# A change to a kernel

A Trainium2 kernel in raw Bass. Each change is traced through the code before it is run; then its result is given, and at the end why.

## The inputs

From the reference program:

~~~python
D_MODEL = 1024
BATCH = 1
SEQ = 256
DEPTH = 2
DEC_BATCH = 1
DEC_SEQ = 256
PAST_LEN = 128
GRID_W = 64
Q_BLOCK = 128
HEAD_DIM = 64
EPS = 1e-6
A_HEADS = 8
A_KV_HEADS = 2
A_GROUP = A_HEADS // A_KV_HEADS
A_WIDTH = A_HEADS * HEAD_DIM
A_KV_WIDTH = A_KV_HEADS * HEAD_DIM
ROT_FREQS = HEAD_DIM // 4
ROPE_THETA = 10000.0
B_HEADS = 4
B_V_DIM = 2 * HEAD_DIM
B_QK_WIDTH = B_HEADS * 2 * HEAD_DIM
B_WIDTH = B_HEADS * B_V_DIM
N_BRANCHES = 2
IN_COLS = A_WIDTH + 2 * A_KV_WIDTH + 2 * B_QK_WIDTH + B_WIDTH + N_BRANCHES * D_MODEL
REL_BUCKETS = 32
REL_MAX_DIST = 128
N_EXPERTS = 16
N_GROUPS = 4
EXPERTS_PER_GROUP = N_EXPERTS // N_GROUPS
TOP_K = 2
D_FF_EXPERT = 512
kernel_name = 'hybrid_gqa_diffattn_grouped_moe_encoder'
_drawn_inputs = setup_inputs
def setup_inputs(seed: int = 0) -> dict:
    key = jax.random.key(seed)
    ks = jax.random.split(key, 32)
    f32 = jnp.float32
    def nrm(k, shape, scale):
        return jax.random.normal(k, shape, f32) * scale
    return {
        'x_prompt': nrm(ks[0], (BATCH, SEQ, D_MODEL), 1.0),
        'x_sample': nrm(ks[1], (DEC_BATCH, DEC_SEQ, D_MODEL), 1.0),
        'c_prompt': nrm(ks[2], (BATCH, D_MODEL), 1.0),
        'c_sample': nrm(ks[3], (DEC_BATCH, D_MODEL), 1.0),
        'w_ada': nrm(ks[4], (DEPTH, D_MODEL, 6 * D_MODEL), 0.5 * D_MODEL ** -0.5),
        'b_ada': nrm(ks[5], (DEPTH, 6 * D_MODEL), 0.02),
        'norm_attn': 1.0 + nrm(ks[6], (DEPTH, D_MODEL), 0.02),
        'norm_ffn': 1.0 + nrm(ks[7], (DEPTH, D_MODEL), 0.02),
        'w_in': nrm(ks[8], (DEPTH, D_MODEL, IN_COLS), D_MODEL ** -0.5),
        'q_norm_a': 1.0 + nrm(ks[9], (DEPTH, HEAD_DIM), 0.02),
        'k_norm_a': 1.0 + nrm(ks[10], (DEPTH, HEAD_DIM), 0.02),
        'lambda_q1': nrm(ks[11], (DEPTH, HEAD_DIM), 0.1),
        'lambda_k1': nrm(ks[12], (DEPTH, HEAD_DIM), 0.1),
        'lambda_q2': nrm(ks[13], (DEPTH, HEAD_DIM), 0.1),
        'lambda_k2': nrm(ks[14], (DEPTH, HEAD_DIM), 0.1),
        'subln_b': 1.0 + nrm(ks[15], (DEPTH, B_V_DIM), 0.02),
        'rel_bias': nrm(ks[16], (REL_BUCKETS, B_HEADS), 0.5),
        'w_branch_a': nrm(ks[17], (DEPTH, A_WIDTH, D_MODEL), A_WIDTH ** -0.5),
        'w_branch_b': nrm(ks[18], (DEPTH, B_WIDTH, D_MODEL), B_WIDTH ** -0.5),
        'w_out': nrm(ks[19], (DEPTH, D_MODEL, D_MODEL), D_MODEL ** -0.5),
        'w_router': nrm(ks[20], (D_MODEL, N_EXPERTS), D_MODEL ** -0.5),
        'router_bias': nrm(ks[21], (N_EXPERTS,), 0.01),
        'w_gate': nrm(ks[22], (DEPTH, N_EXPERTS, D_MODEL, D_FF_EXPERT), D_MODEL ** -0.5),
        'w_up': nrm(ks[23], (DEPTH, N_EXPERTS, D_MODEL, D_FF_EXPERT), D_MODEL ** -0.5),
        'w_down': nrm(ks[24], (DEPTH, N_EXPERTS, D_FF_EXPERT, D_MODEL), D_FF_EXPERT ** -0.5),
        'final_norm': 1.0 + nrm(ks[25], (D_MODEL,), 0.02),
    }
def setup_inputs(seed=0):
    import zlib
    import numpy as np
    out = dict(_drawn_inputs(seed))
    spreads = {}
    factors = {'norm_attn': 3.598,
     'q_norm_a': 8.0,
     'k_norm_a': 5.418,
     'lambda_q1': 3.363,
     'lambda_k1': 3.605,
     'lambda_q2': 3.302,
     'lambda_k2': 3.561,
     'subln_b': 3.761,
     'final_norm': 2.797}
    for name, (base, spread) in spreads.items():
        noise = np.random.default_rng([zlib.crc32(name.encode()), seed]).standard_normal(out[name].shape)
        drawn = base * np.exp(spread * noise) if base else spread * noise
        out[name] = __import__('jax').numpy.asarray(drawn.astype(out[name].dtype))
    for name, factor in factors.items():
        out[name] = (out[name] * factor).astype(out[name].dtype)
    return out
~~~

## The kernel

This version passes the check below. Parts that the changes do not touch are left out, as marked.

~~~python
import math
from contextlib import ExitStack
import numpy as np
import concourse.bass as bass
from concourse import mybir
F32 = mybir.dt.float32
F32R = mybir.dt.float32r
I32 = mybir.dt.int32
ALU = mybir.AluOpType
ACT = mybir.ActivationFunctionType
AX = mybir.AxisListType.X
P = 128
D = 1024
KC = D // P
SEQ = 256
GROUPS = 2
TOK = SEQ * GROUPS
TT = TOK // P
DEPTH = 2
HD = 64
A_HEADS = 8
A_GROUP = 4
B_HEADS = 4
# ... lines 24 to 26 left out
NE = 16
# ... lines 28 to 33 left out
MC = MODS * KC
# ... lines 35 to 51 left out
ADA_FIRST = 2 * KC // 4
ADA_ROUND = 4
# ... lines 54 to 173 left out
    for half in range(2):
        for gate, y in (("ga", "ya"), ("gb", "yb")):
# ... lines 176 to 209 left out
def psum_uses(keys):
    turn, count, out = {}, [0] * 8, {}
    for key, ring in keys:
        k = turn.get(ring, 0)
        turn[ring] = k + 1
        bank = ring[k % len(ring)]
# ... lines 216 to 226 left out
def layer_uses(layer):
    for what, i in first_steps(layer):
# ... lines 229 to 259 left out
    for what, i in merge_order():
        gate, y, j = steps[i]
# ... lines 262 to 277 stand in the diff
def final_uses():
    for g in range(GROUPS):
        for half in range(2):
            yield ("gate_row", g, half), (0, 1, 4, 5)
# ... lines 282 to 288 stand in the diff
    layer_count = layer_uses_of[DEPTH - 1][1]
# ... lines 290 to 292 left out
    with ctx:
        def sb(name, shape, dt=F32):
            return ctx.enter_context(nc.sbuf_tensor(name, shape, dt))
# ... lines 296 to 301 stand in the diff
            ring = [under.enter_context(nc.sbuf_tensor(f"ring{s}", [P, 4096], F32)) for s in range(RING)]
            hT = under.enter_context(nc.sbuf_tensor("hT", [P, KC, TOK], F32))
        w_lo = [sb(f"w_lo{s}", [P, 4096], F32R) for s in range(4)]
        w_hi = sb("w_hi", [P, W_BUFS, KC, P], F32R)
        x_hi = sb("x_hi", [P, KC, TOK], F32R)
        x_lo = sb("x_lo", [P, KC, TOK], F32R)
        xT = sb("xT", [P, KC, TOK])
        bias = sb("bias", [P, B_HEADS, 2, SEQ])
# ... lines 310 to 312 left out
            zone = under.enter_context(nc.sbuf_tensor("zone", [P, 13 * 1024], F32))
# ... lines 314 to 316 left out
        def part(at, n):
            return z[:, at:at + n]
# ... lines 319 to 328 left out
        mT = part(4096, 4096).rearrange("p (c t) -> p c t", c=KC)
# ... lines 330 to 337 left out
        rows_tok = part(0, 4096).rearrange("p (t d) -> p t d", t=TT)
# ... lines 339 to 359 left out
        with ExitStack() as under:
            tmp = under.enter_context(nc.sbuf_tensor("tmp", [P, 2, TOK], F32))
# ... lines 362 to 366 left out
        rstd = sb("rstd", [P, TOK])
# ... lines 368 to 373 left out
        mod = sb("mod", [P, MC, GROUPS])
        mul1 = sb("mul1", [P, 2, KC, GROUPS])
        w_rout = sb("w_rout", [P, KC, NE])
        rb = sb("rb", [P, NE])
        lam_s = part(10264, 6 * DEPTH).rearrange("p (i v l) -> p i v l", i=3, v=2)
        eps = sb("eps", [P, 1])
        warm = sb("warm", [P, 1])
# ... lines 381 to 386 left out
        sc = part(10240, 64).rearrange("p (t e) -> p t e", t=TT)
        biased = part(10304, 64).rearrange("p (t e) -> p t e", t=TT)
        small = part(10368, 160).rearrange("p (i e) -> p i e", i=10)
# ... lines 390 to 398 stand in the diff
        order_in = part(12064, 64)
        first_two = part(12128, 64)
        gw = sb("gw", [P, 2, TT])
        in_first = tmp[:, 1, :].rearrange("p (t n) -> p t n", t=TT)
# ... lines 403 to 420 left out
        bank = [ctx.enter_context(nc.psum_tensor(f"bank{b}", [P, 512], F32)) for b in range(8)]
        def K(name, rows=P):
# ... lines 423 to 432 stand in the diff
        S = {n: sem(n) for n in names}
        full = [sem(f"full{b}") for b in range(8)]
        free = [sem(f"free{b}") for b in range(8)]
        layer_sems = list(S.values()) + full + free
        landed = [sem(f"landed{s}") for s in range(RING)]
        used = [sem(f"used{s}") for s in range(RING)]
# ... lines 439 to 444 stand in the diff
        go = sem("go")
        planned = sem("planned")
        sp_passed = sem("sp_passed")
        passed = sem("passed")
# ... lines 449 to 467 left out
        in_pool = sem("in_pool")
# ... lines 469 to 492 left out
        class Own:
            def __init__(self, eng, handle):
                self.eng, self.handle, self.n = eng, handle, 0
            def step(self, ins):
                ins.then_inc(self.handle, 1)
                self.n += 1
            def last(self):
                self.eng.wait_ge(self.handle, self.n)
            def upto(self, n):
                self.eng.wait_ge(self.handle, n)
        def wait_full(eng, use, key):
            b, n = use[key]
            eng.wait_ge(full[b], n + 1)
            return bank[b]
        def freed(ins, use, key):
            ins.then_inc(free[use[key][0]], 1)
        def pairs_of(eng):
            eng.wait_ge(S["plan_ready"], 1)
# ... lines 511 to 513 left out
        def pairs_until(eng, layer):
            eng.wait_ge(planned, layer + 1)
            return eng.value_load(plan_i[0:1, 1:2], min_val=0, max_val=(DEPTH - 1) * MAX_TILES // 2)
        def wait_landed(eng, layer, b):
            s = SLOT[b]
            all_parts = sum(PARTS.get(x, 1) for x in BLOCKS if SLOT[x] == s)
            parts = sum(PARTS.get(x, 1) for x in BLOCKS if SLOT[x] == s and TURN[x] <= TURN[b])
            eng.wait_ge(landed[s], layer * (16 * all_parts) + 16 * parts)
# ... lines 522 to 532 stand in the diff
                dst = ring[SLOT[b]][:, :]
                if b.startswith("ada"):
# ... lines 535 to 623 left out
        def _(pe):
            mm = nc.tensor.matmul
            def take(use, key):
                b, n = use[key]
                if n:
                    pe.wait_ge(free[b], n)
                return bank[b]
            def done(use, key, ins):
                ins.then_inc(full[use[key][0]], 1)
            def keep_warm(out, n):
                for _ in range(n):
                    mm(out[:, 0:2 * P], K("ident"), const[:, 0:2 * P], start=True, stop=True)
# ... lines 636 to 676 left out
            def ada_rows(layer, i):
# ... lines 678 to 682 left out
                first, last = (i - nth, i - nth + ADA_ROUND - 1) if i >= ADA_FIRST else (i, i)
# ... lines 684 to 701 left out
                    ins = nc.tensor.transpose(ps[:, q * P:(q + 1) * P], tmp[:, nth % 2, q * P:(q + 1) * P], K("ident"))
# ... lines 703 to 736 left out
                    ins = nc.tensor.transpose(ps[:, at:at + P], got[0][:, t, c * P:(c + 1) * P], K("ident"))
# ... lines 738 to 763 left out
            for layer in range(DEPTH):
# ... lines 765 to 784 left out
                for q in QKV_ORDER:
# ... lines 786 to 790 left out
                            ins = nc.tensor.transpose(ps[:, t * P:(t + 1) * P], vaT[:, t * P:(t + 1) * P], K("ident"))
# ... lines 792 to 802 left out
                    elif q.startswith("vb"):
# ... lines 804 to 809 left out
                        for k in range(KC):
                            tok = slice(t * P, (t + 1) * P)
# ... lines 812 to 898 left out
                for what, n in merge_order():
                    gate, y, j = steps[n]
                    if what == "turn_b":
                        ps = take(layer_use, ("turn_b", n))
                        pe.wait_ge(S["ob_ready"], n + 1)
                        for t in range(TT):
                            ins = nc.tensor.transpose(ps[:, t * P:(t + 1) * P], qbT[:, n, t * P:(t + 1) * P], K("ident"))
# ... lines 906 to 911 stand in the diff
                            nc.tensor.drain().then_inc(used[SLOT[b]], 1)
                        continue
                    if j == 0:
                        pe.wait_ge(S["o_lo_ready"], 4 if gate == "ga" else 8)
                    ps = take(layer_use, (y, j))
# ... lines 917 to 920 left out
                    done(layer_use, (y, j), ins)
                nc.tensor.drain().then_inc(used[SLOT["bra"]], 1)
                nc.tensor.drain().then_inc(used[SLOT["brb"]], 1)
                for j in range(KC):
                    b = f"wo{j // 4}"
                    in_group(("out", j), OUT_GROUPS + j, first=(j == 0), before=KC)
# ... lines 927 to 950 stand in the diff
                for t in range(TT):
# ... lines 952 to 964 stand in the diff
                    for m in range(2 * TT):
                        ins = mm(ps[:, 0:MAX_TILES], at_place[:, m, :], in_tile[:, m, :], start=(m == 0),
                                 stop=(m == 2 * TT - 1))
                    done(layer_use, "map", ins)
                ps = take(layer_use, "ranks")
                pe.wait_ge(S["pick_ready"], 1)
                width = (TT + 1) * NE
                mm(ps[:, 0:width], K("tri"), picked, start=True, stop=False)
# ... lines 973 to 981 stand in the diff
                        if c == MAP_AT:
                            row_map()
                        for t in range(TT):
                            ins = mm(bank[4 + half][:, (c % 4) * P:(c % 4 + 1) * P], rows_tok[:, t, c * P:(c + 1) * P],
                                     in_first[:, t, :], start=(t == 0), stop=(t == TT - 1))
                    ins.then_inc((S["first_half"], xgT_done)[half], 1)
# ... lines 988 to 996 left out
                        ins = nc.tensor.transpose(bank[6][:, f * P:(f + 1) * P], act_rows[:, f * P:(f + 1) * P], K("ident"))
# ... lines 998 to 1010 left out
                def down(par, q, at):
# ... lines 1012 to 1014 left out
                    for k in range(FC // 2):
                        f = q[1] * (FC // 2) + k
                        for half in range(2):
                            cols = slice(half * 512, half * 512 + 512)
# ... lines 1019 to 1023 left out
                def gate(n, par, h, at, buffers=part_hi):
# ... lines 1025 to 1029 left out
                def expert(p, par, last=False):
                    n = (before + p) * 2 + par
                    ends_here = last and par == 1
                    first = 2 + 6 * par
# ... lines 1034 to 1088 left out
        def _(act):
            af = nc.scalar.activation
# ... lines 1091 to 1113 left out
            for t in range(TT):
                act.wait_ge(in_x[t], 16)
                af(x_square, got[0][:, t, :], ACT.Square, accum_out=x_rms[:, 0, t:t + 1]).then_inc(x_mean, 1)
# ... lines 1117 to 1119 left out
            af(cs[:, :, cs_at:cs_at + GROUPS].rearrange("p k g -> p g k"), cg[:, :, :], ACT.Silu).then_inc(silu_done, 1)
            af(x_rms[:, 1, :], x_rms[:, 0, :], ACT.Sqrt, bias=eps[:, 0:1], scale=1.0 / D).then_inc(x_mean, 1)
            def x_factors():
                act.wait_ge(x_rstd, 1)
                act.wait_ge(in_const, 16)
                for t in range(TT):
                    af(x_diag[:, t, :], K("ident"), ACT.Identity, scale=x_rms[:, 0, t:t + 1]).then_inc(x_diag_ready, 1)
                act.wait_ge(set_dve, 1)
                af(lam_s[0:1, 1, :, :], lam_s[0:1, 0, :, :], ACT.Exp).then_inc(set_act, 1)
            def rel_bias_rows(first, last):
                for h in range(first, last):
                    ps = wait_full(act, layer_use, ("bias", h))
# ... lines 1132 to 1136 left out
            def group_square(g, c):
                b, n = layer_use[("turned", g, c // 2)]
                act.wait_ge(free[b], n + 1)
                tok = slice(g * SEQ, (g + 1) * SEQ)
                af(hT[:, c, tok], xT[:, c, tok], ACT.Square).then_inc(S["sq_ready"], 1)
            def group_root(g):
# ... lines 1143 to 1152 stand in the diff
                    wait_full(act, layer_use, group_key(n - W_BUFS))
                if c == 0 or n == QKV_GROUPS - 4:
                    wait_landed(act, layer, b)
                    nc.scalar.sem_inc(passed, 1)
                nc.scalar.copy(w_hi[:, n % W_BUFS, :, :], group_view(ring[SLOT[b]], b, c)).then_inc(S["w_hi_ready"], 1)
# ... lines 1158 to 1161 left out
            def norm_split(layer):
                for what in SPLIT_ORDER[layer]:
# ... lines 1164 to 1170 left out
                    if layer == 0 and what in ("x0", "x4"):
                        act.wait_ge(S["mod_ready"], 1 + c // 4)
# ... lines 1173 to 1176 left out
                    act.wait_ge(S["xn_ready"], c + 1)
                    for g in range(GROUPS):
                        tok = slice(g * SEQ, (g + 1) * SEQ)
                        h = hT[:, c, tok]
                        if c in SCALE_DVE:
                            ins = af(x_hi[:, c, tok], h, ACT.Identity, bias=mod[:, c, g:g + 1])
                        else:
                            ins = af(h, h, ACT.Identity, bias=mod[:, c, g:g + 1], scale=mul1[:, 0, c, g:g + 1])
                    if c not in SCALE_DVE:
                        ins.then_inc(S["h_ready_a"], 1)
# ... lines 1187 to 1199 stand in the diff
                if i < ADA_FIRST and nth >= 2:
                    wait_full(act, layer_use, ("ada_cols", ADA_ORDER[layer][nth - 2]))
                nc.scalar.copy(tmp[:, nth % 2, :], ps[:, :]).then_inc(S["ada_rows"], 1)
                act.wait_ge(S["ada_rows"], nth + 1)
                nc.scalar.sem_inc(free[layer_use[("ada_rows", i)][0]], 1)
            for layer in range(DEPTH):
                layer_use = layer_uses_of[layer][0]
                if layer:
                    nc.scalar.drain().then_inc(arrived, 1)
                    act.wait_ge(go, layer)
                    nc.scalar.sem_inc(passed, 1)
# ... lines 1211 to 1243 left out
                def head_root(r):
# ... lines 1245 to 1247 left out
                    bias_, scale = (eps, 1.0 / HD) if r == 4 else (head_eps, 1.0)
# ... lines 1249 to 1274 left out
                        nc.scalar.sem_inc(S["qkb_ready"], 1)
# ... lines 1276 to 1279 left out
                def branch_high(n):
                    gate, _, j = steps[n]
# ... lines 1282 to 1310 left out
                def values_b_out(k, own):
                    c, g = B_UNITS[k]
                    ps = wait_full(act, use, ("values_b", k))
                    for t in range(2):
                        af(squares[:, t, 0:P], ps[:, t * P:(t + 1) * P], ACT.Square, scale=inv_b[:, k % 2, 0, t:t + 1],
                           accum_out=ob_rms[:, 0, 2 * k + t:2 * k + t + 1]).then_inc(S["act_own"], 1)
                        af(qbT[:, c, g * SEQ + t * P:g * SEQ + (t + 1) * P], ps[:, t * P:(t + 1) * P], ACT.Identity,
                           scale=inv_b[:, k % 2, 0, t:t + 1]).then_inc(S["act_own"], 1)
# ... lines 1319 to 1344 left out
                for c in range(4):
                    nc.scalar.copy(o_hi["ga"][c], qaT[:, c, :]).then_inc(S["o_hi_ready"], 1)
                for n, (gate, y, j) in enumerate(steps):
                    ps = wait_full(act, use, (gate, j))
                    if n >= 2:
                        b, uses = use[steps[n - 2][1:]]
                        act.wait_ge(free[b], uses + 1)
                    af(gates[:, n % 2, :], ps[:, :], ACT.Sigmoid).then_inc(S["gate_ready"], 1)
# ... lines 1353 to 1357 left out
                    nc.scalar.sem_inc(free[use[(gate, j)][0]], 1)
# ... lines 1359 to 1362 left out
                for c in range(KC):
                    if c == 0:
                        wait_full(act, use, ("gb", KC - 1))
# ... lines 1366 to 1402 stand in the diff
                    nc.scalar.copy(part_hi[h], ring[EXPERT_SLOTS[0][1]][:, h * 2048:(h + 1) * 2048])\
                        .then_inc(part_hi_ready, 1)
                before = earlier
                def high(k, p, par, h, buf, at):
                    act.wait_ge(part_used, PARTS_BEFORE + at + 1 - len(part_hi))
                    if h == 0:
                        act.wait_ge(w_landed[par][k], (before + p) * 16 + 16)
# ... lines 1410 to 1417 left out
                def places(p, par):
                    first = 2 + 6 * par
                    return (before + p) * 2 + par, (before + p) * 12 + first, [(first + 2 + i) % 4 for i in range(9)]
                def expert_begin(p, par, last=False):
# ... lines 1422 to 1426 left out
                    af(silu[:, par, :], bank[0][:, :], ACT.Silu).then_inc(silu_ready, 1)
# ... lines 1428 to 1498 left out
        def _(dve):
# ... lines 1500 to 1544 left out
                    own0.step(v.tensor_scalar(sub, sub, 1.0 - lam_init(l), None, ALU.mult))
                own0.last()
# ... lines 1547 to 1564 stand in the diff
                v.tensor_tensor(group_view(w_lo[SLOT[b]], b, c), group_view(ring[SLOT[b]], b, c),
                                w_hi[:, n % W_BUFS, :, :].bitcast(F32), ALU.subtract).then_inc(S["w_lo_ready"], 1)
            def norm_scale(c):
                if c not in SCALE_DVE:
                    v.tensor_tensor(hT[:, c, :], xT[:, c, :], rstd[:, :], ALU.mult).then_inc(S["xn_ready"], 1)
                    return
                for g in range(GROUPS):
                    tok = slice(g * SEQ, (g + 1) * SEQ)
                    ins = v.scalar_tensor_tensor(hT[:, c, tok], xT[:, c, tok], mul1[:, 0, c, g:g + 1], rstd[:, tok],
                                                 ALU.mult, ALU.mult)
                ins.then_inc(S["xn_ready"], 1)
            def norm_low(c):
                dve.wait_ge(S["x_hi_ready"], c + 1)
                if c not in SCALE_DVE:
                    v.tensor_tensor(x_lo[:, c, :], hT[:, c, :], x_hi[:, c, :].bitcast(F32), ALU.subtract)\
                        .then_inc(S["x_lo_ready"], 1)
                    return
                for g in range(GROUPS):
                    tok = slice(g * SEQ, (g + 1) * SEQ)
# ... lines 1584 to 1602 stand in the diff
                for n in range(ADA_ROUND if i >= ADA_FIRST else 1):
                    own.step(v.tensor_reduce(mod[:, 4 * (i + n):4 * (i + n) + 4, :],
                                             parts[:, :, n * GROUPS:(n + 1) * GROUPS, :], AX, ALU.add))
                own.last()
                v.sem_inc(free[layer_use[("ada_cols", i)][0]], 1)
            def ada_finish(own, which, m0, m1):
# ... lines 1609 to 1618 left out
                v.sem_inc(S["mod_ready"], 1)
# ... lines 1620 to 1631 left out
                v.sem_inc(S["mod_ready"], 1)
            def group_rstd(own, g):
                b, n = layer_use[("sumsq", g)]
                dve.wait_ge(free[b], n + 1)
                tok = slice(g * SEQ, (g + 1) * SEQ)
# ... lines 1637 to 1670 left out
            for layer in range(DEPTH):
# ... lines 1672 to 1755 left out
                        v.sem_inc(S["vaT_ready"], 1)
# ... lines 1757 to 1767 left out
                def branch_low(n):
                    gate, _, j = steps[n]
                    cols = slice(j * P, (j + 1) * P)
# ... lines 1771 to 1847 left out
                def out_low(n):
# ... lines 1849 to 1853 left out
                    b, uses = use[("turn_b", n - 4)]
# ... lines 1855 to 1859 left out
                def rows_scale(c):
                    rows = qbT[:, c, :].rearrange("p (g t d) -> p g t d", g=GROUPS, t=2)
# ... lines 1862 to 1867 left out
                own.step(v.reciprocal(ob_rms[:, 0, :], ob_rms[:, 1, :]))
# ... lines 1869 to 1874 stand in the diff
                        .then_inc(S["x_lo_ready"], 1)
                for n, (gate, y, j) in enumerate(steps):
# ... lines 1877 to 1887 left out
                    ps = wait_full(dve, use, (y, j))
# ... lines 1889 to 1894 stand in the diff
                        for y in ("ya", "yb"):
                            b, uses = use[(y, j)]
                            dve.wait_ge(free[b], uses + 1)
                        v.tensor_tensor(mT[:, j, :], mT[:, j, :], root[:, j % 2, :], ALU.add)\
                            .then_inc(S["m_ready"], 1)
                merged_low(KC - 1)
# ... lines 1901 to 1921 stand in the diff
                    dve.wait_ge(part_hi_ready, earlier * 12 + h + 1)
# ... lines 1923 to 1929 stand in the diff
                own.step(v.tensor_tensor(biased[:, :, :], sc[:, :, :], rb[:, :].unsqueeze(1).to_broadcast([P, TT, NE]),
# ... lines 1931 to 2056 left out
                def low(k, par, h, buf, at):
                    dve.wait_ge(part_hi_ready, at + 1)
                    cols = slice(h * 2048, (h + 1) * 2048)
# ... lines 2060 to 2069 left out
                def expert(p, par, last=False):
                    n = (before + p) * 2 + par
                    ends_here = last and par == 1
                    first = 2 + 6 * par
# ... lines 2074 to 2126 left out
                v.tensor_copy(row_i[:, :, :], row_f[:, 0:2, :]).then_inc(S["index_ready"], 1)
# ... lines 2128 to 2155 left out
                    v.tensor_scalar(gate_diag[:, g, c, :], K("ident"), mod[:, 5 * KC + c, g:g + 1], None, ALU.mult)\
                        .then_inc(diag_ready, 1)
            def gated_sum(t):
# ... lines 2159 to 2162 left out
                dve.wait_ge(gate_rows_ready, 2 * GROUPS)
                v.tensor_tensor(got[0][:, t, :], got[0][:, t, :], gate_rows[:, t // 2, :], ALU.mult).then_inc(gated, 1)
            def scaled_rows(t):
# ... lines 2166 to 2168 left out
                for half in range(2):
                    ps = wait_full(dve, final_use, ("x_tok", t, half))
                    cols = slice(half * 512, (half + 1) * 512)
# ... lines 2172 to 2181 left out
        def _(pool):
            nc.gpsimd.sem_inc(index_now, INDEX_BEFORE)
            pool.wait_ge(landed[SLOT["kb"]], 32)
            pool.dma_start(const[:, HEAD_W:KEPT_W], t_in["const"][:, HEAD_W:KEPT_W]).then_inc(in_rest, 16)
# ... lines 2186 to 2191 stand in the diff
                if layer == 0:
                    pool.wait_ge(rel_ready, 2)
                    pool.dma_start(rel_dram, rel_rows).then_inc(rel_out, 16)
                    pool.wait_ge(rel_out, 16)
                    for t in range(2):
# ... lines 2197 to 2204 stand in the diff
                                            bass.IndirectOffsetOnAxis(ap=index, axis=0),
                                            bounds_check=TOK - 1, oob_is_err=False).then_inc(xg_landed[par], 16)
                def scatter(par, index):
                    pool.indirect_dma_start(y_dram, bass.IndirectOffsetOnAxis(ap=index, axis=0), y_row[:, par, :],
                                            None, bounds_check=2 * TOK - 1, oob_is_err=False).then_inc(y_sent[par], 16)
                pool.wait_ge(S["index_ready"], 1)
                pool.wait_ge(h2_out, layer * (16 * TT) + 16 * TT)
                nc.gpsimd.sem_inc(passed, 1)
                gather(1, row_i[:, 0, 1:2])
                before, rest = pairs_of(pool)
                def index_of(which, p, tile, par, nth):
# ... lines 2216 to 2218 left out
                    nc.gpsimd.sem_inc(passed, 1)
                    return now
                def fetch(p, par):
                    pool.wait_ge(xgT_done, (before + p) * 2 + par + 1)
                    nc.gpsimd.sem_inc(passed, 1)
                    gather(par, index_of(0, p, p * 2 + par + 2, par, 2 * par + 1))
                def send(p, par, last=False):
                    index = index_of(1, p, p * 2 + par, par, par + 1 if last else 2 * par + 2)
                    pool.wait_ge(y_ready, (before + p) * 2 + par + 2)
                    nc.gpsimd.sem_inc(passed, 1)
# ... lines 2229 to 2268 left out
~~~

## The check

Each version is built for the chip and then run in the instruction-level simulator with its race detector on. The run must end, and the outputs must be finite and agree with the reference within bounds. A version can fail by a data race, a semaphore race, a deadlock, NaN or inf, wrong values, a read of memory that it has not written, or a refusal by the build. The simulator fills memory that was never written with NaN and refuses most reads of bytes that still belong to an earlier tile.

## Change 1, to the kernel above

~~~diff
--- before.py
+++ after.py
@@ -262,16 +262,17 @@
         if what == "turn_b":
             yield ("turn_b", i), (4, 5, 6, 7)
         else:
+            if what == "gate" and i == ROUTE_AT:
+                yield "route_add", (4,)
             yield (gate if what == "gate" else y, j), (0, 1, 2, 3)
     for j in range(KC):
         yield ("out", j), (4, 5, 6, 7)
-    yield "mean2", (3,)
-    yield "spread2", (2,)
-    yield "router", (0,)
-    yield "scores", (1,)
     for half in range(2):
         for t in range(TT):
-            yield ("rows", t, half), (4, 5, 6, 7)
+            yield ("rows", t, half), (t,)
+    yield "router", (4,)
+    yield "mean2", (5,)
+    yield "scores", (6,)
     yield "ranks", (1,)
     yield "map", (7,)
 X_BANKS = ((6, 7), (2, 3), (0, 1), (4, 5))
@@ -282,7 +283,8 @@
     for t in range(TT):
         for half in range(2):
             yield ("x_tok", t, half), (X_BANKS[t][half],)
-SHIFT_ACT = (0, 2, 4, 5, 7)
+ROUTE_AT = 8
+ROUTE_WARM = 28
 SCALE_DVE = (0, 4)
 def build_trunk(nc, t_in, y_prompt, y_sample):
     layer_uses_of = [psum_uses(layer_uses(layer)) for layer in range(DEPTH)]
@@ -296,6 +298,7 @@
         def sem(name):
             return ctx.enter_context(nc.semaphore(name))
         h2_dram = nc.dram_tensor("rows_by_token", (TOK, D), F32, kind="Internal").ap()
+        shift_dram = nc.dram_tensor("shift_by_group", (GROUPS, D), F32, kind="Internal").ap()
         y_dram = nc.dram_tensor("y_by_choice", (2 * TOK, D), F32, kind="Internal").ap()
         rel_dram = nc.dram_tensor("bias_by_distance", (P, B_HEADS, 512), F32, kind="Internal").ap()
         with ExitStack() as under:
@@ -390,9 +393,12 @@
         wide = part(10528, 320).rearrange("p (i t e) -> p i t e", i=5, t=TT)
         pick = part(10848, 128).rearrange("p (i t e) -> p i t e", i=2, t=TT)
         logits = part(12288, TOK)
-        tok_root2 = part(12800, TT)
-        tok_rstd2 = part(12808, TT)
-        spread_diag = part(8192, TOK).rearrange("p (t n) -> p t n", t=TT)
+        tok_root2 = part(10976, TT)
+        tok_rstd2 = part(10984, TT)
+        route_const = rstd[:, 256:256 + GROUPS * NE].rearrange("p (g e) -> p g e", g=GROUPS)
+        shift_rows = part(8192, GROUPS * D).rearrange("p (g d) -> p g d", g=GROUPS)
+        out_squares = part(11264, 2 * TOK).rearrange("p (i t) -> p i t", i=2)
+        route_a = rstd[:, 0:GROUPS * KC * NE].rearrange("p (g k e) -> p g k e", g=GROUPS, k=KC)
         beats = part(11392, 512).rearrange("p (i q a b) -> p i q a b", i=2, a=EPG, b=EPG)
         picked = part(11904, (TT + 1) * NE)
         rank = part(11984, (TT + 1) * NE)
@@ -423,10 +429,10 @@
             at, n = CONST_COLS[name]
             return const[0:rows, at:at + n]
         names = ["mod_ready", "ada_rows", "x_hi_ready", "x_lo_ready", "w_hi_ready", "w_lo_ready",
-                 "vaT_ready", "sq_ready", "sumsq_ready", "xn_ready", "h_ready_a", "h_ready_v", "qkb_ready",
+                 "vaT_ready", "sq_ready", "xn_ready", "h_ready_a", "z_ready", "z_last", "sq_added", "sq_last", "tok_rstd", "raw_ready", "route_ready", "qkb_ready",
                  "v_ready", "rope_in", "rope_done",                  "oa_ready", "ob_root", "got_weighed", "mix_ready", "ob_ready", "gate_ready", "m_ready", "br_hi_ready", "br_lo_ready",
                  "o_hi_ready", "o_lo_ready", "logits_ready", "score_ready",
-                 "rows_ready", "first_ready", "root_ready", "diag2_ready", "first_half", "first_hi", "first_lo", "pick_ready", "map_ready", "index_ready",
+                 "rows_ready", "first_ready", "root_ready", "first_half", "first_hi", "first_lo", "pick_ready", "map_ready", "index_ready",
                  "act_own", "dve_own", "plan_ready"]
         for slot in ("a0", "a1", "b"):
             names += [f"nmax_{slot}", f"exp_{slot}", f"prob_{slot}", f"pT_{slot}"]
@@ -439,6 +445,8 @@
         w_landed = [[sem(f"w_landed{par}{k}") for k in range(3)] for par in range(2)]
         xg_landed = [sem(f"xg_landed{par}") for par in range(2)]
         h2_out = sem("h2_out")
+        shift_out = sem("shift_out")
+        shift_back = sem("shift_back")
         index_now = sem("index_now")
         got_rows = [sem(f"got_rows{t}") for t in range(TT)]
         arrived = sem("arrived")
@@ -522,11 +530,6 @@
         def group_view(slot, b, c):
             n = W_IN[b][1] if b in W_IN else 512
             return slot[:, 0:KC * n].rearrange("p (k n) -> p k n", k=KC)[:, :, c * P:(c + 1) * P]
-        def wait_h(eng, c):
-            if c in SHIFT_ACT:
-                eng.wait_ge(S["h_ready_a"], KC - len(SCALE_DVE) + SHIFT_ACT.index(c) + 1)
-            else:
-                eng.wait_ge(S["h_ready_v"], [k for k in range(KC) if k not in SHIFT_ACT].index(c) + 1)
         @block.sync
         def _(sp):
             def load(layer, b):
@@ -906,6 +909,12 @@
                         done(layer_use, ("turn_b", n), ins)
                         continue
                     if what == "gate":
+                        if n == ROUTE_AT:
+                            ps = take(layer_use, "route_add")
+                            pe.wait_ge(S["route_ready"], 1)
+                            done(layer_use, "route_add", mm(ps[:, 0:GROUPS * KC * NE], K("ones"),
+                                                            route_a.rearrange("p g k e -> p (g k e)"), start=True,
+                                                            stop=True))
                         b = f"{gate}{j // 4}"
                         in_group((gate, j), group_no(b, j % 4))
                         if j % 4 == 3:
@@ -927,24 +936,35 @@
                     if j % 4 == 3:
                         nc.tensor.drain().then_inc(used[SLOT[b]], 1)
                 before = pairs_until(pe, layer)
-                ps = take(layer_use, "mean2")
-                keep_warm(ps, 5)
-                pe.wait_ge(S["sumsq_ready"], 1)
+                def turn_chunk(t, c):
+                    key = ("rows", t, c // 4)
+                    if c % 4 == 0:
+                        take(layer_use, key)
+                    if c < KC - 1:
+                        pe.wait_ge(S["z_ready"], c + 1)
+                    else:
+                        pe.wait_ge(S["z_last"], 1)
+                    ins = nc.tensor.transpose(bank[t][:, c % 4 * P:(c % 4 + 1) * P], mT[:, c, t * P:(t + 1) * P], K("ident"))
+                    if c % 4 == 3:
+                        done(layer_use, key, ins)
+                mean = take(layer_use, "mean2")
+                pe.wait_ge(S["sq_added"], KC - 2)
                 for t in range(TT):
-                    ins = mm(ps[:, t:t + 1], tmp[:, 0, t * P:(t + 1) * P], K("ones")[:, 0:1], start=True, stop=True)
+                    mm(mean[:, t:t + 1], tmp[:, 0, t * P:(t + 1) * P], K("ones")[:, 0:1], start=(t == 0), stop=False)
+                for t in range(TT):
+                    for c in range(4):
+                        turn_chunk(t, c)
+                pe.wait_ge(S["sq_last"], 1)
+                for t in range(TT):
+                    ins = mm(mean[:, t:t + 1], out_squares[:, (KC - 1) % 2, t * P:(t + 1) * P], K("ones")[:, 0:1],
+                             start=False, stop=(t == TT - 1))
                 done(layer_use, "mean2", ins)
-                ps = take(layer_use, "spread2")
-                keep_warm(ps, 4)
-                pe.wait_ge(S["diag2_ready"], 1)
-                done(layer_use, "spread2", mm(ps[:, :], K("ones"), spread_diag.rearrange("p t n -> p (t n)"),
-                                              start=True, stop=True))
-                ps = take(layer_use, "router")
-                keep_warm(ps, 3)
+                raw = take(layer_use, "router")
                 pe.wait_ge(in_pool, 16 * 2)
+                pe.wait_ge(S["z_last"], 1)
                 for k in range(KC):
-                    wait_h(pe, k)
                     j = 32 * (k % 4)
-                    ins = mm(ps[j:j + NE, :], w_rout[:, k, :], hT[:, k, :], start=(k < 4), stop=(k >= KC - 4))
+                    ins = mm(raw[j:j + NE, :], w_rout[:, k, :], mT[:, k, :], start=(k < 4), stop=(k >= KC - 4))
                 done(layer_use, "router", ins)
                 ps = take(layer_use, "scores")
                 pe.wait_ge(S["logits_ready"], 1)
@@ -952,13 +972,11 @@
                     ins = mm(ps[:, t * NE:(t + 1) * NE], logits[:, t * P:(t + 1) * P], K("by_expert"),
                              start=True, stop=True)
                 done(layer_use, "scores", ins)
-                for half in range(2):
-                    for t in range(TT):
-                        ps = take(layer_use, ("rows", t, half))
-                        for q in range(4):
-                            ins = nc.tensor.transpose(ps[:, q * P:(q + 1) * P], hT[:, 4 * half + q, t * P:(t + 1) * P],
-                                                      K("ident"))
-                        done(layer_use, ("rows", t, half), ins)
+                for t in range(TT):
+                    for c in range(4, KC):
+                        turn_chunk(t, c)
+                pe.wait_ge(free[layer_use["mean2"][0]], layer_use["mean2"][1] + 1)
+                keep_warm(bank[layer_use["mean2"][0]], ROUTE_WARM)
                 def row_map():
                     ps = take(layer_use, "map")
                     pe.wait_ge(S["map_ready"], 1)
@@ -973,9 +991,10 @@
                 for k in range(1, TT + 1):
                     ins = mm(ps[:, k * NE:width], K("ones"), picked[:, 0:width - k * NE], start=False, stop=(k == TT))
                 done(layer_use, "ranks", ins)
-                pe.wait_ge(free[layer_use["mean2"][0]], layer_use["mean2"][1] + 1)
                 keep_warm(bank[layer_use["mean2"][0]], 3)
-                pe.wait_ge(S["rows_ready"], 2 * TT)
+                for t in range(TT):
+                    b, n = layer_use[("rows", t, 1)]
+                    pe.wait_ge(free[b], n + 1)
                 pe.wait_ge(S["first_ready"], TT)
                 for half in range(2):
                     for c in range(4 * half, 4 * half + 4):
@@ -1143,10 +1162,17 @@
                 ps = wait_full(act, layer_use, ("sumsq", g))
                 freed(af(root[:, 0, g * SEQ:(g + 1) * SEQ], ps[:, 0:SEQ], ACT.Sqrt, bias=eps[:, 0:1], scale=1.0 / D),
                       layer_use, ("sumsq", g))
-            def norm_square(use, what, c, out):
-                b, n = use[(what, c)]
+            def norm_square(use, c):
+                b, n = use[("out", c)]
                 act.wait_ge(free[b], n + 1)
-                af(out[:, c, :], xT[:, c, :], ACT.Square).then_inc(S["sq_ready"], 1)
+                if c >= 2:
+                    act.wait_ge(S["sq_added"], max(1, c - 2))
+                af(out_squares[:, c % 2, :], xT[:, c, :], ACT.Square).then_inc(S["sq_ready"], 1)
+            def scaled(c):
+                for g in range(GROUPS):
+                    tok = slice(g * SEQ, (g + 1) * SEQ)
+                    ins = af(mT[:, c, tok], xT[:, c, tok], ACT.Identity, scale=mul1[:, 1, c, g:g + 1])
+                ins.then_inc(S["z_ready"], 1)
             def high_part(layer, n):
                 b, c = W_GROUPS[n]
                 if n >= W_BUFS:
@@ -1187,13 +1213,6 @@
                         act.wait_ge(S["h_ready_a"], [k for k in range(KC) if k not in SCALE_DVE].index(c) + 1)
                         ins = nc.scalar.copy(x_hi[:, c, :], hT[:, c, :])
                     ins.then_inc(S["x_hi_ready"], 1)
-            def norm_shift():
-                for n, c in enumerate(SHIFT_ACT):
-                    act.wait_ge(S["xn_ready"], KC + n + 1)
-                    for g in range(GROUPS):
-                        h = hT[:, c, g * SEQ:(g + 1) * SEQ]
-                        ins = af(h, h, ACT.Identity, bias=mod[:, 3 * KC + c, g:g + 1], scale=mul1[:, 1, c, g:g + 1])
-                    ins.then_inc(S["h_ready_a"], 1)
             def ada_copy(i):
                 ps = wait_full(act, layer_use, ("ada_rows", i))
                 nth = ADA_ORDER[layer].index(i) if i < ADA_FIRST else ADA_FIRST + (i - ADA_FIRST) // ADA_ROUND
@@ -1366,37 +1385,32 @@
                     act.wait_ge(S["m_ready"], c + 1)
                     nc.scalar.copy(x_hi[:, c, :], mT[:, c, :]).then_inc(S["x_hi_ready"], 1)
                 high_part(layer, OUT_GROUPS + W_BUFS - 1)
-                for c in range(KC):
-                    norm_square(use, "out", c, mT)
+                act.wait_ge(S["mod_ready"], 3 - layer)
+                for c in range(KC - 1):
+                    norm_square(use, c)
+                    scaled(c)
                     if OUT_GROUPS + W_BUFS + c < len(W_GROUPS):
                         high_part(layer, OUT_GROUPS + W_BUFS + c)
-                ps = wait_full(act, use, "mean2")
-                freed(af(tok_root2, ps[:, 0:TT], ACT.Sqrt, bias=eps[:, 0:1], scale=1.0 / D), use, "mean2")
-                act.wait_ge(free[use["mean2"][0]], use["mean2"][1] + 1)
-                nc.scalar.sem_inc(S["root_ready"], 1)
-                af(warm[:, 0:1], eps[:, 0:1], ACT.Sigmoid)
+                af(warm[:, 0:1], eps[:, 0:1], ACT.Sqrt)
                 earlier = pairs_until(act, layer)
-                act.wait_ge(w_landed[0][0], earlier * 16 + 16)
                 def first_gate_high(h):
                     nc.scalar.copy(gate_hi_first[h], ring[EXPERT_SLOTS[0][0]][:, h * 2048:(h + 1) * 2048])\
                         .then_inc(part_hi_ready, 1)
+                act.wait_ge(w_landed[0][0], earlier * 16 + 16)
+                nc.scalar.sem_inc(passed, 1)
+                wait_full(act, use, ("out", KC - 1))
                 first_gate_high(0)
-                norm_shift()
+                ps = wait_full(act, use, "mean2")
+                af(tok_root2, ps[:, 0:TT], ACT.Sqrt, bias=eps[:, 0:1], scale=1.0 / D).then_inc(S["root_ready"], 1)
+                act.wait_ge(S["root_ready"], 1)
+                nc.scalar.sem_inc(free[use["mean2"][0]], 1)
+                af(warm[:, 0:1], eps[:, 0:1], ACT.Sigmoid)
                 ps = wait_full(act, use, "router")
                 nc.scalar.copy(logits, ps[:, :]).then_inc(S["logits_ready"], 1)
                 act.wait_ge(S["logits_ready"], 1)
                 nc.scalar.sem_inc(free[use["router"][0]], 1)
-                ps = wait_full(act, use, "scores")
-                af(sc[:, :, :].rearrange("p t e -> p (t e)"), ps[:, 0:TT * NE], ACT.Sigmoid).then_inc(S["score_ready"], 1)
-                act.wait_ge(S["score_ready"], 1)
-                nc.scalar.sem_inc(free[use["scores"][0]], 1)
-                for half in range(2):
-                    for t in range(TT):
-                        ps = wait_full(act, use, ("rows", t, half))
-                        nc.scalar.copy(rows_tok[:, t, half * 512:(half + 1) * 512], ps[:, :])\
-                            .then_inc(S["rows_ready"], 1)
-                        act.wait_ge(S["rows_ready"], TT * half + t + 1)
-                        nc.scalar.sem_inc(free[use[("rows", t, half)][0]], 1)
+                act.wait_ge(S["raw_ready"], 1)
+                af(sc[:, :, :], sc[:, :, :], ACT.Sigmoid).then_inc(S["score_ready"], 1)
                 first_gate_high(1)
                 act.wait_ge(w_landed[0][1], earlier * 16 + 16)
                 for h in range(2):
@@ -1547,18 +1561,14 @@
             def x_root_inverse():
                 dve.wait_ge(x_mean, TT + 1)
                 v.reciprocal(x_rms[:, 0, :], x_rms[:, 1, :]).then_inc(x_rstd, 1)
-            def add_square(own, before, c):
+            def add_square(before, c):
                 if c == 0:
                     return
                 dve.wait_ge(S["sq_ready"], before + c + 1)
-                first = mT[:, 0, :] if c == 1 else tmp[:, 0, :]
                 if c > 1:
-                    own.last()
-                ins = v.tensor_tensor(tmp[:, 0, :], first, mT[:, c, :], ALU.add)
-                if c < KC - 1:
-                    own.step(ins)
-                else:
-                    ins.then_inc(S["sumsq_ready"], 1)
+                    dve.wait_ge(S["sq_added"], c - 1)
+                first = out_squares[:, 0, :] if c == 1 else tmp[:, 0, :]
+                v.tensor_tensor(tmp[:, 0, :], first, out_squares[:, c % 2, :], ALU.add).then_inc(S["sq_added"], 1)
             def low_part(n):
                 b, c = W_GROUPS[n]
                 dve.wait_ge(S["w_hi_ready"], n + 1)
@@ -1584,19 +1594,17 @@
                     ins = v.scalar_tensor_tensor(x_lo[:, c, tok], hT[:, c, tok], mod[:, c, g:g + 1],
                                                  x_hi[:, c, tok].bitcast(F32), ALU.add, ALU.subtract)
                 ins.then_inc(S["x_lo_ready"], 1)
-            def norm_apply(own, wide_rstd):
-                for c in range(KC):
-                    ins = v.tensor_tensor(hT[:, c, :], xT[:, c, :], wide_rstd[:, :], ALU.mult)
-                    if c in SHIFT_ACT:
-                        ins.then_inc(S["xn_ready"], 1)
-                        continue
-                    own.step(ins)
-                    own.last()
-                    for g in range(GROUPS):
-                        h = hT[:, c, g * SEQ:(g + 1) * SEQ]
-                        ins = v.tensor_scalar(h, h, mul1[:, 1, c, g:g + 1], mod[:, 3 * KC + c, g:g + 1],
-                                              ALU.mult, ALU.add)
-                    ins.then_inc(S["h_ready_v"], 1)
+            def route_inputs():
+                dve.wait_ge(in_pool, 16 * 2)
+                for g in range(GROUPS):
+                    ins = v.tensor_tensor(route_a[:, g, :, :], w_rout[:, :, :],
+                                          mod[:, 3 * KC:4 * KC, g].unsqueeze(2).to_broadcast([P, KC, NE]), ALU.mult)
+                ins.then_inc(S["route_ready"], 1)
+            def route_sum(use):
+                ps = wait_full(dve, use, "route_add")
+                v.tensor_reduce(route_const[:, :, :], ps[:, 0:GROUPS * KC * NE]
+                                .rearrange("p (g k e) -> p g e k", g=GROUPS, k=KC), AX, ALU.add)\
+                    .then_inc(free[use["route_add"][0]], 1)
             def ada_sum(own, i):
                 ps = wait_full(dve, layer_use, ("ada_cols", i))
                 parts = ps[:, :].rearrange("p (q j r) -> p q r j", q=4, j=4)
@@ -1869,6 +1877,7 @@
                 own.last()
                 for c in range(B_HEADS):
                     rows_scale(c)
+                route_inputs()
                 def merged_low(c):
                     dve.wait_ge(S["x_hi_ready"], KC + c + 1)
                     v.tensor_tensor(x_lo[:, c, :], mT[:, c, :], x_hi[:, c, :].bitcast(F32), ALU.subtract)\
@@ -1889,6 +1898,8 @@
                     dst = mT[:, j, :] if y == "ya" else root[:, j % 2, :]
                     v.tensor_tensor(dst, ps[:, :], gates[:, n % 2, :], ALU.mult)\
                         .then_inc(free[use[(y, j)][0]], 1)
+                    if n == ROUTE_AT + 2:
+                        route_sum(use)
                     if QKV_GROUPS + W_BUFS + n < OUT_GROUPS + W_BUFS - 2:
                         low_part(QKV_GROUPS + W_BUFS + n)
                     if y == "yb":
@@ -1901,21 +1912,20 @@
                 for n in (2, 1):
                     low_part(OUT_GROUPS + W_BUFS - n)
                 for j in range(KC):
+                    if j > 0:
+                        add_square(2 * KC * min(layer, 1), j - 1)
                     add_gated(use, ("out", j), j, 0)
                     if OUT_GROUPS + W_BUFS + j < len(W_GROUPS):
                         low_part(OUT_GROUPS + W_BUFS + j)
-                    if j > 0:
-                        add_square(own, 2 * KC * min(layer, 1), j - 1)
-                add_square(own, 2 * KC * min(layer, 1), KC - 1)
-                dve.wait_ge(S["root_ready"], 1)
-                own.step(v.reciprocal(tok_rstd2, tok_root2))
-                own.last()
-                v.tensor_tensor(spread_diag, K("ident").unsqueeze(1).to_broadcast([P, TT, P]),
-                                tok_rstd2.unsqueeze(2).to_broadcast([P, TT, P]), ALU.mult).then_inc(S["diag2_ready"], 1)
-                norm_apply(own, wait_full(dve, use, "spread2"))
-                own.last()
-                dve.wait_ge(S["xn_ready"], KC + len(SHIFT_ACT))
-                v.sem_inc(free[use["spread2"][0]], 1)
+                b, uses = use[("out", KC - 1)]
+                dve.wait_ge(free[b], uses + 1)
+                v.tensor_tensor(out_squares[:, (KC - 1) % 2, :], xT[:, KC - 1, :], xT[:, KC - 1, :], ALU.mult)\
+                    .then_inc(S["sq_last"], 1)
+                for g in range(GROUPS):
+                    tok = slice(g * SEQ, (g + 1) * SEQ)
+                    ins = v.tensor_scalar(mT[:, KC - 1, tok], xT[:, KC - 1, tok], mul1[:, 1, KC - 1, g:g + 1], None,
+                                          ALU.mult)
+                ins.then_inc(S["z_last"], 1)
                 earlier = pairs_until(dve, layer)
                 first_gate = EXPERT_SLOTS[0][0]
                 def first_gate_low(h):
@@ -1923,7 +1933,29 @@
                     cols = slice(h * 2048, (h + 1) * 2048)
                     v.tensor_tensor(w_low[first_gate][:, cols], ring[first_gate][:, cols], gate_hi_first[h].bitcast(F32),
                                     ALU.subtract).then_inc(part_lo_ready, 1)
+                def rows_normed(half):
+                    for t in range(TT):
+                        ps = wait_full(dve, use, ("rows", t, half))
+                        cols = slice(512 * half, 512 * half + 512)
+                        freed(v.scalar_tensor_tensor(rows_tok[:, t, cols], ps[:, :], tok_rstd2[:, t:t + 1],
+                                                     shift_rows[:, t // 2, cols], ALU.mult, ALU.add),
+                              use, ("rows", t, half))
                 first_gate_low(0)
+                dve.wait_ge(S["root_ready"], 1)
+                v.reciprocal(tok_rstd2, tok_root2).then_inc(S["tok_rstd"], 1)
+                dve.wait_ge(S["tok_rstd"], 1)
+                dve.wait_ge(shift_back, (layer + 1) * 16 * GROUPS)
+                rows_normed(0)
+                ps = wait_full(dve, use, "scores")
+                dve.wait_ge(free[use["route_add"][0]], use["route_add"][1] + 1)
+                own.step(v.tensor_tensor(sc[:, :, :], ps[:, 0:TT * NE].rearrange("p (t e) -> p t e", t=TT),
+                                         tok_rstd2.unsqueeze(2).to_broadcast([P, TT, NE]), ALU.mult))
+                own.last()
+                by_group = sc[:, :, :].rearrange("p (g t) e -> p g t e", g=GROUPS)
+                v.tensor_tensor(by_group, by_group, route_const[:, :, :].unsqueeze(2).to_broadcast([P, GROUPS, 2, NE]),
+                                ALU.add).then_inc(S["raw_ready"], 1)
+                v.sem_inc(free[use["scores"][0]], 1)
+                rows_normed(1)
                 own.step(v.memset(picked[:, TT * NE:(TT + 1) * NE], 0.0))
                 dve.wait_ge(S["score_ready"], 1)
                 dve.wait_ge(in_pool, 16 * 2)
@@ -2186,6 +2218,7 @@
             pool.dma_start(w_rout[:, :, :], t_in["w_router"].rearrange("(k p) e -> p k e", p=P)).then_inc(in_pool, 16)
             pool.dma_start(rb[:, :], t_in["router_bias"].partition_broadcast(P)).then_inc(in_pool, 16)
             for layer in range(DEPTH):
+                layer_use = layer_uses_of[layer][0]
                 if layer:
                     pool.wait_ge(go, layer)
                     nc.gpsimd.sem_inc(passed, 1)
@@ -2197,8 +2230,17 @@
                         src = bass.AP(tensor=rel_dram.tensor, offset=SEQ - 1 - t * P,
                                       ap=[[B_HEADS * 512 - 1, P], [512, B_HEADS], [1, SEQ]])
                         pool.dma_start(bias[:, :, t, :], src).then_inc(rel_back, 16)
+                pool.wait_ge(S["mod_ready"], 3 - layer)
+                for g in range(GROUPS):
+                    pool.dma_start(shift_dram[g:g + 1, :].rearrange("o (c p) -> p (o c)", p=P),
+                                   mod[:, 3 * KC:4 * KC, g], allow_slow_non_contiguous=True).then_inc(shift_out, 16)
+                pool.wait_ge(shift_out, (layer + 1) * 16 * GROUPS)
+                pool.wait_ge(S["m_ready"], KC)
+                for g in range(GROUPS):
+                    pool.dma_start(shift_rows[:, g, :], shift_dram[g].partition_broadcast(P)).then_inc(shift_back, 16)
                 for t in range(TT):
-                    pool.wait_ge(S["rows_ready"], TT + t + 1)
+                    b, n = layer_use[("rows", t, 1)]
+                    pool.wait_ge(free[b], n + 1)
                     pool.dma_start(h2_dram[t * P:(t + 1) * P, :], rows_tok[:, t, :]).then_inc(h2_out, 16)
                 def gather(par, index):
                     pool.indirect_dma_start(xg[:, par, :], None, h2_dram,
~~~

### Trace

1. The hunks, in order.
 - `layer_uses`: "route_add" on bank 4 inside the merge; rows(t, half) on bank t; router 4, mean2 5, scores 6; spread2 gone.
 - Constants: `ROUTE_AT` 8, `ROUTE_WARM` 28. DRAM: `shift_dram` (2, 1024).
 - Zone views: `tok_root2` 10976, `tok_rstd2` 10984, `shift_rows` 8192..10240, `out_squares` 11264..12288. In `rstd`: `route_a` 0..256 and `route_const` 256..288.
 - Semaphores: `z_ready`, `z_last`, `sq_added`, `sq_last`, `tok_rstd`, `raw_ready`, `route_ready`, `shift_out`, `shift_back`; `h_ready_v`, `sumsq_ready`, `diag2_ready` and `wait_h` removed.
 - PE: route_add matmul, mean2 in two parts, transposes of `mT`, router on `mT`, more warming, waits on `free` for rows.
 - ACT: squares into two slots, `scaled` into `mT`, an early warm-up `Sqrt`, in-place sigmoid, no row copies.
 - DVE: `route_inputs`, `route_sum`, squares, last chunk of z, `rows_normed`, raw scores.
 - Pool: shift out to DRAM and back broadcast; row stores wait on `free`.

2. Algebra. Old h = x·rstd·mul1 + shift. New z = x·mul1; rows = zᵀ·rstd + shift through `scalar_tensor_tensor`, with one PSUM input, one [P,1] scalar and one SBUF input, which is legal on VectorE. Router logit = rstd·(z·w) + Σ shift·w. `K("ones")` against `route_a` sums over partitions; the reduce over k of "p g e k" finishes the constant per (g, e). `by_group` splits the 4 token tiles as 2 groups of 2, matching `shift_rows[:, t // 2]`. The values agree.

3. Squares ring. `add_square` runs for c = 0..6 and returns at c = 0, so `sq_added` ends at 6 = KC - 2, which the PE waits for. ACT at c = 2 rewrites slot 0 after `sq_added` 1 (squares 0 and 1 read); c = 3 waits 1; c = 4 waits 2, and square 2 was read by the second add; c = 6 waits 4. Slot 1 for chunk 7 is written by DVE after its own read of square 5, and that order holds since `add_square` at c = 6 waits for `sq_added` 5, which the add that read square 5 raises. Closed by `max(1, c - 2)`.

4. Could moving `add_square(j - 1)` ahead of `add_gated(j)` deadlock? It needs ACT's square j-1, which needs free of out j-1, incremented one trip earlier. Of the out products, ACT's `high_part` in between needs only out j-2 full. At j = 7 it needs square 6, which needs `sq_added` 4, given at j = 5. No cycle.

5. mean2 accumulation in bank 5. The first matmul has start at t = 0 only; by the Trainium skill's PSUM page that clears the bits of the whole bank, so columns 1..3 overwrite and set theirs. The second pass uses start=False and adds square 7. The transposes in between go to banks 0..3. Sum of eight squares; correct. ACT reads after `wait_full`, and the PE warms bank 5 only after its free.

6. Other banks. Bank 4: turn_b, route_add, out, router; the PE takes route_add before gate 8 exactly where `layer_uses` yields it. `route_sum` frees it at n = 10, before out takes it. Router's bank is read by the ACT copy before `logits_ready`, for which the PE waits ahead of scores and the later use of `bank[4]`. Rows half 1 takes bank t after `rows_normed(0)` frees it. Rows 16..31 of each router quadrant are stale but written by out, so the copy of all of `ps` meets written finite bytes.

7. Shift path. Pool waits `mod_ready` 3 - layer, then `shift_out` 32 per layer, then `m_ready` 8, and DVE waits `shift_back` 32 per layer. Here the DMAs reading `shift_dram` are issued after a wait for the full count of those that wrote it. The lines of `ada_finish` that fix the count 3 - layer are partly left out; layer 0 visibly uses values 1 and 2 for x0 and x4, so 3 is consistent. Other residents of 8192..10240 and further users of `rstd` are also left out.

8. `scaled(c)` overwrites `mT[:, c]`, which `merged_low` read on DVE. ACT's `norm_square` waits for out c's free, from an `add_gated` issued after `merged_low(KC - 1)` on in-order DVE. Closed.

9. Now the readers of z. Writers: ACT for c = 0..6, each `ins.then_inc(S["z_ready"], 1)`; DVE for c = 7, `z_last`. The PE before router waits, in order: `sq_added` 6; `turn_chunk` for c = 0..3 only, thus `z_ready` 1..4; `sq_last` 1; free of bank 4; `in_pool`; `z_last` 1. Then router reads `mT[:, k, :]` for all k = 0..7. What covers k = 4, 5, 6?
 - k = 4, 5: `sq_added` 6 follows `sq_ready` for square 6, which ACT completes after `scaled(4)` and `scaled(5)`, earlier in its strict FIFO. Covered.
 - k = 6: ACT's order is `norm_square(use, c)` then `scaled(c)`. At c = 6 the square raises `sq_ready`, and the write of `mT[:, 6]` comes after it. `sq_added` 6 says nothing about that write.

10. Could another path carry `scaled(6)` to the PE? `z_last` and `sq_last` come from DVE, which waits for free of out 7, its own increment. Out 7 needs w_hi of group OUT_GROUPS + 7, made by ACT at c = 7 - W_BUFS, after `scaled` of that c; this reaches 6 only if W_BUFS is 1. The value is left out, but DVE's `for n in (2, 1): low_part(OUT_GROUPS + W_BUFS - n)` prepares two groups before out 0, and ACT makes OUT_GROUPS + W_BUFS - 1 before its out loop, which means at least 2. So c is at most 5. The bank frees before router come from DVE. ACT's root, which would imply `scaled(6)`, is not awaited before router; `free[mean2]` is awaited only later. The `z_ready` 7 wait sits in the second turn loop, after router and scores. The suspicion stays open: `mm(raw[j:j + NE, :], w_rout[:, 6, :], mT[:, 6, :])` and ACT's write of `mT[:, 6]` are unordered.

11. In time, ACT has a short scale to finish while DVE adds square 6 and handles chunk 7 and the PE does 16 transposes, so the values may well be right. The missing edge is there regardless, for the race detector to see in layer 0.

12. Remaining places. `sc` in place: DVE `raw_ready`, ACT sigmoid, `score_ready`. `beats` and `picked` overlap `out_squares`, but DVE writes them after `root_ready`, which follows the last mean2 matmul. `first_gate_high(0)` now follows out 7 full. Row stores and the PE wait for rows(t, 1) free, given by DVE after both halves. Nothing further fails.

13. Forecast: the algebra, rings and bank counts hold. The one fault found is the router's read of chunk 6 of `mT` with no wait that covers ACT's write. It should be reported as a data race before any output is compared; the residual doubt is whether the detector works from ordering or only from observed overlap.

Verdict before the run: it fails with a data race (chance of passing: 17 in 100).

### Result

The version failed with a data race.

~~~text
RaceCondition: Single-core race (core 0)
READ(zone) without proper synchronization with prior op WRITE(zone) which is Activation instruction #316, but this READ is only synchronized with Activation instructions through #315.
Prior Instruction I-6737 : ACT Activation out=[dt.float32@zone_set+7168:[[13312, 128], [1, 256]]] in=[dt.float32@xT_set+3072:[[4096, 128], [1, 256]], 0, dt.float32@mul1_set+28:[[32, 128], [1, 1]], 0] func=ActivationFunctionType.Identity 
Current Instruction I-2534 :  PE Matmult out=[dt.float32@bank4_set+32768:[[512, 16], [1, 512]]] in=[dt.float32@zone_set+7168:[[13312, 128], [1, 512]], dt.float32@w_rout_set+96:[[128, 128], [1, 16]]] start_tensor_calc=False stop_tensor_calc=True tile_size=(128, 32) tile_position=(0, 64) 
~~~

## Trying a fix

Steps 9 and 10 found this fault: Activation #316, writing zone+7168, is the second half of `scaled(6)`, and PE reads `mT[:, 6, :]` at tile position (0, 64). The router needs `z_ready` at `KC - 1`; the row transposes already wait per chunk.

~~~diff
--- before.py
+++ after.py
@@ -962,4 +962,5 @@
                 raw = take(layer_use, "router")
                 pe.wait_ge(in_pool, 16 * 2)
+                pe.wait_ge(S["z_ready"], KC - 1)
                 pe.wait_ge(S["z_last"], 1)
                 for k in range(KC):
~~~

`scaled` raises `z_ready` once for each of chunks 0 to 6, on the second write of each, so a count of 7 covers every ACT write that the router reads, and `z_last` covers chunk 7. ACT reaches the seventh increment without needing the router, so no cycle arises. What remains is a second fault that the first one hid, most likely in the shift rows, the left-out residents of the zone or the later row waits. Chance of passing: 77 in 100.

The patched version passed the check.

The pass confirms that the missing wait was the only fault the check found; the patched version was not run on a chip. The wait cures the race. It gives up overlap of the products for early chunks with the last scale; a wait inside the `k` loop would keep it. The try's "second half of `scaled(6)`" is false: columns from `zone+7168` and `mul1_set+28` belong to group 0, the first half.

## Why change 1 failed

What decides is that a count raised by a compute instruction covers that instruction and the compute instructions before it on its engine, not the write issued next. That follows from the code and from the message; the Trainium skill's big-picture page calls unsynchronised concurrent access a real hazard. Before the change `wait_h(pe, k)` guarded every chunk inside the router loop. A chip would lack this edge too, so damage is possible there, but none was observed.

The trace in hindsight. One sentence of step 10 is false: not all bank frees awaited before router come from DVE. The takes of the rows banks 1..3 also count ACT's `nc.scalar.sem_inc(free[use[(gate, j)][0]], 1)`. ACT issues those in the merge, before `scaled(6)`, so the conclusion stands. Step 9's list of the PE's waits is also incomplete: it leaves out the takes of bank 5 for "mean2" and of banks 0..3 for the rows, and neither covers `scaled(6)`. Steps 9 and 10 decided it.

Step 10 inferred W_BUFS of at least 2 from the `low_part` loop, since its value is left out; the result agrees, as W_BUFS of 1 would have ordered the pair. Step 7's `mod_ready` count and the residents of 8192..10240 and of `rstd` rested on left-out lines; the patched version keeps them all, so they hold in the simulator. Step 11's "layer 0" is likely; the message names no layer. Step 13's doubt about the detector is settled: it reports missing order. Step 11's timing remark was not tested.

To carry over. When a matmul loop is moved to read chunks that another engine writes one by one, compare the highest count already awaited with the last chunk read, and look for another chain of waits that covers the chunks between, as `sq_added` did here for chunks 4 and 5. A semaphore raised by an instruction issued just before the write does not cover that write.
